# A change to a kernel

A Trainium2 kernel in Tile. Each change is traced through the code before it is run; then its result is given, and at the end why.

## The inputs

From the reference program:

~~~python
D_MODEL = 2048
BATCH = 1
SEQ = 256
DEPTH = 1
HEAD_DIM = 128
N_HEADS_A = 8
N_HEADS_B = 8
MIX_WIDTH = (N_HEADS_A + N_HEADS_B) * HEAD_DIM
KV_RANK = 256
IDX_HEADS = 16
IDX_DIM = 64
TOPK_MAX = 256
N_BUCKETS = 32
MAX_DISTANCE = 128
D_FF = 5632
CONV_WIDTH = 3
Q_BLOCK = 128
EPS = 1e-6
COL_SIZES = (
    N_HEADS_A * HEAD_DIM,
    KV_RANK,
    IDX_HEADS * IDX_DIM,
    IDX_DIM,
    IDX_HEADS,
    N_HEADS_B * HEAD_DIM,
    N_HEADS_B * HEAD_DIM,
    N_HEADS_B * HEAD_DIM,
    N_HEADS_B,
)
D_IN = sum(COL_SIZES)
kernel_name = 'hymba_dsa_fox_convffn_layer'
_drawn_inputs = setup_inputs
def setup_inputs(seed: int = 0) -> dict:
    key = jax.random.key(seed)
    ks = jax.random.split(key, 15)
    f32 = jnp.float32
    n = lambda k, s: jax.random.normal(k, s, f32)
    return {
        'x': n(ks[0], (BATCH, SEQ, D_MODEL)),
        'w_in': n(ks[1], (DEPTH, D_MODEL, D_IN)) * D_MODEL ** -0.5,
        'kv_norm_g': 1.0 + 0.02 * n(ks[2], (DEPTH, KV_RANK)),
        'w_uk': n(ks[3], (DEPTH, N_HEADS_A, HEAD_DIM, KV_RANK)) * KV_RANK ** -0.5,
        'w_uv': n(ks[4], (DEPTH, N_HEADS_A, KV_RANK, HEAD_DIM)) * KV_RANK ** -0.5,
        't5_table': 0.5 * n(ks[5], (N_BUCKETS, N_HEADS_A)),
        'fgate_b': 3.0 + 0.1 * n(ks[6], (DEPTH, N_HEADS_B)),
        'w_o': n(ks[7], (DEPTH, MIX_WIDTH, D_MODEL)) * MIX_WIDTH ** -0.5,
        'norm1_g': 1.0 + 0.02 * n(ks[8], (DEPTH, D_MODEL)),
        'norm2_g': 1.0 + 0.02 * n(ks[9], (DEPTH, D_MODEL)),
        'w_up': n(ks[10], (DEPTH, D_MODEL, 2 * D_FF)) * D_MODEL ** -0.5,
        'conv_w': 0.5 * n(ks[11], (DEPTH, CONV_WIDTH, 2 * D_FF)),
        'conv_b': 0.02 * n(ks[12], (DEPTH, 2 * D_FF)),
        'w_down': n(ks[13], (DEPTH, D_FF, D_MODEL)) * D_FF ** -0.5,
        'final_g': 1.0 + 0.02 * n(ks[14], (D_MODEL,)),
    }
def setup_inputs(seed=0):
    import zlib
    import numpy as np
    out = dict(_drawn_inputs(seed))
    spreads = {}
    factors = {'kv_norm_g': 8.0, 'fgate_b': 35.696, 'norm2_g': 4.828, 'conv_b': 4.455, 'final_g': 7.749}
    for name, (base, spread) in spreads.items():
        noise = np.random.default_rng([zlib.crc32(name.encode()), seed]).standard_normal(out[name].shape)
        drawn = base * np.exp(spread * noise) if base else spread * noise
        out[name] = __import__('jax').numpy.asarray(drawn.astype(out[name].dtype))
    for name, factor in factors.items():
        out[name] = (out[name] * factor).astype(out[name].dtype)
    return out
~~~

## The kernel

This version passes the check below.

~~~python
import math
from contextlib import ExitStack
import numpy as np
import concourse.bass as bass
import concourse.tile as tile
from concourse import mybir
from concourse._compat import with_exitstack
from concourse.masks import make_identity
F32 = mybir.dt.float32
F32R = mybir.dt.float32r
AF = mybir.ActivationFunctionType
ALU = mybir.AluOpType
T = 256
DM = 2048
KT = DM // 128
FF = 5632
FT = FF // 128
EPS = 1e-6
BIG = 1e30
HEADS = 8
NB, MAXD = 32, 128
G1, G2, GF, KVG, FB, CW, CB = 0, 16, 32, 48, 50, 51, 51 + 264
NVEC = CB + 88
NG = CW
RAW, WB, LOOK = 3, 4, 2
MANUAL = ("PE", "Activation", "DVE", "Pool")
@with_exitstack
def layer(ctx: ExitStack, tc: tile.TileContext, xT: bass.AP, vec: bass.AP, onehot: bass.AP,
          table: bass.AP, win: bass.AP, wkv: bass.AP, wo: bass.AP, wup: bass.AP, wdn: bass.AP,
          out: bass.AP):
    nc = tc.nc
    pe, act, dve, pool = nc.tensor, nc.scalar, nc.vector, nc.gpsimd
    PSUM = bass.MemoryType.PSUM
    const = ctx.enter_context(tc.tile_pool(name="const", bufs=1))
    wpool = ctx.enter_context(tc.tile_pool(name="weights", bufs=1))
    tmp = ctx.enter_context(tc.tile_pool(name="tmp", bufs=2))
    psa = ctx.enter_context(tc.tile_pool(name="psa", bufs=3, space=PSUM))
    psb = ctx.enter_context(tc.tile_pool(name="psb", bufs=5, space=PSUM))
    dram = ctx.enter_context(tc.tile_pool(name="dram", bufs=1, space=bass.MemoryType.DRAM))
    ctx.enter_context(tc.manual_schedule(engines={getattr(mybir.EngineType, e) for e in MANUAL}))
    def f32(ap):
        return ap.bitcast(F32)
    clock = [0.0]
    queue = []
    def step(job):
        try:
            job[0] = max(clock[0], job[0]) + next(job[1])
        except StopIteration:
            queue.remove(job)
    def due():
        return min(queue, key=lambda j: j[0])
    def tick(ns):
        clock[0] += ns
        while queue and due()[0] <= clock[0]:
            step(due())
    def later(gen, lag=0):
        job = [clock[0] + lag, gen]
        queue.append(job)
        return job
    def finish(*jobs):
        while any(j in queue for j in jobs):
            step(due())
    def wait(*jobs):
        while any(j in queue for j in jobs):
            yield 200
    vt = const.tile([128, NVEC], F32, name="vt")
    x_sb = const.tile([128, KT, T], F32, name="x_sb")
    xg = const.tile([128, KT, 2, T], F32R, name="xg")
    ident = const.tile([128, 128], F32, name="ident")
    ones = const.tile([128, 2], F32, name="ones")
    mhalf = const.tile([128, 2], F32, name="mhalf")
    dve.memset(ones, 1.0)
    act.activation(mhalf, ones, AF.Copy, scale=-0.5)
    def split(h, l, src, scale=None, n=T):
        if scale is None:
            act.activation(h, src, AF.Copy)
            yield 250 + n * 0.85
            dve.tensor_sub(l, src, f32(h))
        else:
            act.activation(h, src, AF.Copy, scale=scale)
            yield 250 + n * 0.85
            dve.scalar_tensor_tensor(l, src, scale, f32(h), op0=ALU.mult, op1=ALU.subtract)
        yield 200 + n * 1.1
    class Stream:
        def __init__(self):
            self.loads, self.pieces, self.split, self.loaded, self.taken = [], [], 0, 0, 0
            self.ready, self.jobs = [], []
        def add(self, src, n, before=None, cuts=None):
            for o in range(0, n, 1024):
                self.pieces.append((len(self.loads), o, min(1024, n - o), before))
            self.loads.append((src, n, cuts))
        def load(self, upto):
            while self.loaded <= min(upto, len(self.loads) - 1):
                src, n, cuts = self.loads[self.loaded]
                raw = wpool.tile([128, 2048], F32, name="raw", bufs=RAW)
                self.loads[self.loaded] = raw
                cuts = cuts or [(0, n, None)]
                for o, e, other in cuts:
                    if other:
                        other()
                    nc.sync.dma_start(raw[:, o:e], src[:, o:e])
                self.loaded += 1
        def prepare(self, upto):
            yield from wait(*self.jobs[:-1])
            while self.split <= min(upto, len(self.pieces) - 1):
                e, o, n, before = self.pieces[self.split]
                if o == 0:
                    self.load(e + RAW - 1)
                wh = wpool.tile([128, 1024], F32R, name="wh", bufs=WB)
                wl = wpool.tile([128, 1024], F32R, name="wl", bufs=WB)
                if before:
                    yield from before(o // 1024)
                raw = self.loads[e]
                for c in range(0, n, 512 if self.split < 2 else 1024):
                    m = min(512 if self.split < 2 else 1024, n - c)
                    yield from split(wh[:, c:c + m], wl[:, c:c + m], raw[:, o + c:o + c + m], n=m)
                self.ready.append((wh, wl))
                self.split += 1
        def take(self):
            self.jobs = self.jobs[-1:]
            self.jobs.append(later(self.prepare(self.taken + LOOK)))
            while len(self.ready) <= self.taken:
                step(due())
            self.taken += 1
            return self.ready[self.taken - 1]
    ws = Stream()
    def mac(acc, wh, wl, r, first, last):
        pe.matmul(acc, wh, r, start=first, stop=False, skip_group_check=True)
        pe.matmul(acc[:, 0], wl, r[:, 0], start=False, stop=last, skip_group_check=True)
    def evict(acc, out=None):
        t = tmp.tile([128, T], F32, name="ev_t")
        act.activation(t, acc[:, 1], AF.Copy)
        yield 550
        u = tmp.tile([128, T], F32, name="ev_u", bufs=3) if out is None else out
        dve.tensor_add(u, acc[:, 0], t)
        yield 500
        return u
    def proj(n, rhs):
        acc = psa.tile([128, 2, T], F32, name="acc")
        for k in range(n):
            if k % 8 == 0:
                wh, wl = ws.take()
            c = slice(k % 8 * 128, k % 8 * 128 + 128)
            mac(acc, wh[:, c], wl[:, c], rhs(k), k == 0, k == n - 1)
            tick(325)
        return acc
    def xrhs(k):
        return xg[:, k]
    def token_scale(sqsums, width):
        ps = psb.tile([128, 512], F32, name="att")
        for tt in range(2):
            for n, q in enumerate(sqsums):
                pe.matmul(ps[:, tt:tt + 1], q[:, tt * 128:tt * 128 + 128], ones[:, 0:1],
                          start=(n == 0), stop=(n == len(sqsums) - 1))
        yield 700
        v = tmp.tile([128, 2], F32, name="ts_v")
        dve.tensor_scalar(v, ps[:, 0:2], 1.0 / width, EPS, op0=ALU.mult, op1=ALU.add)
        yield 200
        r = tmp.tile([128, 2], F32, name="ts_r")
        e = tmp.tile([128, 2], F32, name="ts_e")
        pool.tensor_tensor(r, v, mhalf, op=ALU.pow)
        yield 850
        r2 = tmp.tile([128, 2], F32, name="ts_r2")
        dve.tensor_mul(e, r, r)
        dve.scalar_tensor_tensor(e, v, -0.5, e, op0=ALU.mult, op1=ALU.mult)
        dve.scalar_tensor_tensor(r2, e, 1.5, r, op0=ALU.add, op1=ALU.mult)
        yield 800
        return r2
    def along_free(r):
        ps = psb.tile([128, 512], F32, name="att")
        for tt in range(2):
            pe.matmul(ps[:, tt * 128:tt * 128 + 128], r[:, tt:tt + 1].to_broadcast([128, 128]), ident,
                      start=True, stop=True)
        yield 900
        return ps[:, :T]
    with ExitStack() as mctx:
        mixp = mctx.enter_context(tc.tile_pool(name="mixp", bufs=1))
        mix = mixp.tile([128, 16, 2, T], F32R, name="mix")
        with ExitStack() as actx:
            ap1 = actx.enter_context(tc.tile_pool(name="ap1", bufs=1))
            ap2 = actx.enter_context(tc.tile_pool(name="ap2", bufs=2))
            sq = ap1.tile([128, T], F32, name="sqsum")
            rs1 = ap1.tile([128, 2], F32, name="rs1")
            rb = ap1.tile([128, T], F32, name="rb")
            rbq = ap1.tile([128, T], F32, name="rbq")
            def squares(c):
                s4 = ap1.tile([128, 4, T], F32, name="s4", tag="e0")
                act.activation(s4, x_sb[:, 4 * c:4 * c + 4], AF.Square)
                yield 1200
                p4 = sq if c == 0 else tmp.tile([128, T], F32, name="p4", bufs=1)
                dve.tensor_reduce(p4, s4.rearrange("p k t -> p t k"), axis=mybir.AxisListType.X, op=ALU.add)
                yield 1300
                if c:
                    pool.tensor_add(sq, sq, p4)
                    yield 900
            def norm1():
                yield from wait(*sqjobs)
                r = yield from token_scale([sq], DM)
                dve.tensor_copy(rs1, r)
                ps = yield from along_free(r)
                act.activation(rb, ps, AF.Copy)
                act.activation(rbq, ps, AF.Copy, scale=128.0 ** -0.5)
                yield 900
            sqjobs = []
            def split_x(c):
                def before(n):
                    for k in (4 * c + 2 * n, 4 * c + 2 * n + 1):
                        yield from split(xg[:, k, 0], xg[:, k, 1], x_sb[:, k], vt[:, G1 + k:G1 + k + 1])
                    if n == 1:
                        sqjobs.append(later(squares(c), 800))
                return before
            def load_x(a, b):
                def go():
                    nc.sync.dma_start(x_sb[:, a:b], xT[:, a:b])
                    if a == 0:
                        nc.scalar.dma_start(vt[:, :NG], vec[:, :NG])
                return go
            ws.add(win[0], 2048, split_x(0), [(0, 512, load_x(0, 2)), (512, 1024, None), (1024, 2048, load_x(2, 4))])
            for c in range(1, 4):
                ws.add(win[c], 2048, split_x(c), [(0, 2048, load_x(4 * c, 4 * c + 4))])
            for n in range(4, 35):
                ws.add(win[n], 2048)
            ws.add(wkv[0], 1024)
            for pr in range(4):
                ws.add(win[35 + 2 * pr], 2048)
                if pr < 3:
                    ws.add(wkv[pr + 1], 1024)
                ws.add(win[36 + 2 * pr], 2048)
            for n in range(16):
                ws.add(wo[n], 2048)
            for n in range(88):
                ws.add(wup[n], 2048)
            for n in range(16):
                for c in (0, 2048, 4096):
                    m = min(2048, FF - c)
                    ws.add(wdn[n][:, c:c + m], m)
            ws.load(1)
            nc.scalar.dma_start(vt[:, NG:], vec[:, NG:])
            make_identity(nc, ident)
            accs = [psa.tile([128, 2, T], F32, name="acc") for _ in range(3)]
            accs.append(psb.tile([128, 2, T], F32, name="att"))
            s = ap1.tile([128, T], F32, name="s")
            kx = ap1.tile([128, 2, 2, T], F32R, name="kx")
            sm = ap1.tile([128, T], F32, name="sm")
            tm = ap1.tile([128, 2, 128], F32, name="tm")
            tn = ap1.tile([128, 2, 8], F32, name="tn")
            nhl = ap1.tile([128, 2, T], F32R, name="nhl")
            pool.memset(f32(kx), 0.0)
            pool.memset(sm, 0.0)
            def per_token():
                ps = psb.tile([128, 512], F32, name="att")
                for tt in range(2):
                    pe.transpose(ps[:, tt * 128:tt * 128 + 128], sm[:, tt * 128:tt * 128 + 128], ident)
                yield 700
                return ps[:, :256].rearrange("p (a c) -> p a c", a=2)
            def index_keys(acc):
                u = yield from evict(acc)
                yield from wait(n1)
                dve.tensor_mul(s, u, rb)
                yield 500
                dve.scalar_tensor_tensor(sm[64:80], s[64:80], 1.0 / 32.0, rb[64:80], op0=ALU.mult, op1=ALU.mult)
                yield from split(kx[0:64, 0, 0], kx[0:64, 1, 0], s[0:64])
                nc.sync.dma_start(f32(kx)[64:128, :, 1], f32(kx)[0:64, :, 0])
                ps = yield from per_token()
                act.activation(tm, ps, AF.Copy)
                yield 600
            def gates():
                yield from wait(mj)
                G = slice(96, 104)
                gw = ap1.tile([128, 5, T], F32, name="gw", tag="e0")
                z, ab, y, y2, pl = (gw[G, n] for n in range(5))
                e = ab
                P1, P2 = 1000, 900
                pool.tensor_scalar(z, s[G], vt[G, FB:FB + 1], None, op0=ALU.add)
                yield P1
                pool.tensor_scalar(y, z, -1.0, None, op0=ALU.mult)
                yield P1
                dve.tensor_tensor(ab, z, y, op=ALU.min)
                yield P2
                act.activation(e, ab, AF.Exp)
                yield 600
                pool.tensor_scalar(y2, e, 2.0, None, op0=ALU.add)
                yield P1
                dve.reciprocal(y, y2)
                yield 2500
                pool.tensor_mul(y, y, e)
                yield P2
                pool.tensor_mul(y2, y, y)
                yield P2
                pool.tensor_scalar(pl, y2, 2.0 / 17, 2.0 / 15, op0=ALU.mult, op1=ALU.add)
                yield P1
                for n in (13, 11, 9, 7, 5, 3, 1):
                    pool.tensor_mul(pl, pl, y2)
                    yield P2
                    pool.tensor_scalar(pl, pl, 2.0 / n, None, op0=ALU.add)
                    yield P1
                pool.tensor_mul(pl, pl, y)
                yield P2
                pool.tensor_scalar(z, z, -1.0, 0.0, op0=ALU.mult, op1=ALU.max)
                yield P1
                pool.tensor_add(pl, pl, z)
                pool.memset(ab, 1.0)
                yield P1
                dve.tensor_tensor_scan(sm[G], ab, pl, 0.0, ALU.mult, ALU.add)
                yield 900
                yield from split(nhl[:, 0], nhl[:, 1], sm)
                ps = yield from per_token()
                act.activation(tn, ps[:, :, 96:104], AF.Copy)
                yield 600
            av = ap1.tile([128, 4, T], F32, name="av", tag="e1")
            csq = [av[:, 2 + rt] for rt in range(2)]
            cT = ap1.tile([128, 2, 2, T], F32R, name="cT")
            def latent_half(rt, acc):
                u = yield from evict(acc)
                yield from wait(n1)
                dve.tensor_mul(av[:, rt], u, rb)
                yield 500
                act.activation(csq[rt], av[:, rt], AF.Square)
                yield 550
            def latent():
                yield from wait(*lj)
                r = yield from token_scale(csq, 256)
                rc = yield from along_free(r)
                for rt in range(2):
                    dve.scalar_tensor_tensor(av[:, rt], av[:, rt], vt[:, KVG + rt:KVG + rt + 1], rc,
                                             op0=ALU.mult, op1=ALU.mult)
                    yield 500
                for rt in range(2):
                    yield from split(cT[:, rt, 0], cT[:, rt, 1], av[:, rt])
            tdd = dram.tile([HEADS, 128, 384], F32, name="tdd")
            def t5():
                oh = ap2.tile([NB, 384], F32, name="oh", tag="p")
                nc.sync.dma_start(oh, onehot)
                tb = ap2.tile([NB, HEADS], F32, name="tb", tag="st")
                nc.sync.dma_start(tb, table)
                yield 10000
                ps = psb.tile([128, 512], F32, name="att")
                pe.matmul(ps[:HEADS, :384], tb, oh, start=True, stop=True)
                yield 1000
                td = ap2.tile([HEADS, 384], F32, name="td", tag="p")
                act.activation(td, ps[:HEADS, :384], AF.Copy)
                yield 1000
                nc.sync.dma_start(tdd[0:HEADS], td[:, None, :].to_broadcast([HEADS, 128, 384]))
            sc = ap1.tile([128, 384], F32, name="sc")
            def causal(t, fill):
                v = t[:, 128:384].rearrange("p (b j) -> p b j", b=2)
                pool.affine_select(v, v, pattern=[[0, 2], [-1, 128]], compare_op=ALU.is_ge, fill=fill,
                                   base=0, channel_multiplier=1)
            def query(acc, scale, box):
                u = yield from evict(acc)
                if scale is not None:
                    pool.tensor_mul(u, u, scale)
                    yield 850
                q = ap2.tile([128, 2, T], F32R, name="qk", bufs=4)
                yield from split(q[:, 0], q[:, 1], u)
                box.append(q)
            def index_scores(i, acc):
                box = []
                yield from query(acc, None, box)
                qi = box[0]
                yield from wait(mj)
                if i:
                    yield from wait(ij[i - 1])
                for tt in (1, 0):
                    nk = 128 + 128 * tt
                    d = psb.tile([128, 512], F32, name="att")
                    dv = d[:, :2 * nk].rearrange("p (a k) -> p a k", a=2)
                    ts = slice(tt * 128, tt * 128 + 128)
                    pe.matmul(dv, qi[:, 0, ts], kx[:, 0, :, :nk], start=True, stop=False)
                    pe.matmul(dv, qi[:, 0, ts], kx[:, 1, :, :nk], start=False, stop=False)
                    pe.matmul(dv, qi[:, 1, ts], kx[:, 0, :, :nk], start=False, stop=True)
                    yield 300 + 2.7 * nk
                    rl = ap2.tile([128, 512], F32, name="rl", tag="kk", bufs=4)
                    act.activation(rl[:, :2 * nk], d[:, :2 * nk], AF.Relu)
                    yield 350 + 1.7 * nk
                    o = sc[:, 0:256] if tt else sc[:, 256:384]
                    for a in range(2):
                        w = tm[:, tt, 64 + 2 * i + a:65 + 2 * i + a]
                        r = rl[:, a * nk:a * nk + nk]
                        if i == 0 and a == 0:
                            dve.tensor_scalar(o, r, w, None, op0=ALU.mult)
                        else:
                            dve.scalar_tensor_tensor(o, r, w, o, op0=ALU.mult, op1=ALU.add)
            wk = ap1.tile([128, 384], F32, name="wk")
            m8 = ap1.tile([128, 16], F32, name="m8")
            mb = ap1.tile([128, 384], F32, name="mb")
            def topk():
                yield from wait(*ij)
                yield 800
                causal(sc, -3e38)
                yield 1000
                for r in range(8):
                    for tt in (1, 0):
                        c = slice(0, 256) if tt else slice(256, 384)
                        src = wk if r else sc
                        dve.max(m8[:, tt * 8:tt * 8 + 8], src[:, c])
                        dve.match_replace(wk[:, c], m8[:, tt * 8:tt * 8 + 8], src[:, c], -3e38)
                        yield 1500
                dve.tensor_tensor(mb, wk, sc, op=ALU.is_equal)
                dve.tensor_scalar(mb, mb, -BIG, None, op0=ALU.mult)
            pts = []
            def head(q, k, comb, v, col, slot):
                lg = psb.tile([128, 512], F32, name="att")
                for tt in range(2):
                    ts = slice(tt * 128, tt * 128 + 128)
                    o = lg[:, tt * T:tt * T + T]
                    pe.matmul(o, q[:, 0, ts], k[:, 0], start=True, stop=False)
                    pe.matmul(o, q[:, 0, ts], k[:, 1], start=False, stop=False)
                    pe.matmul(o, q[:, 1, ts], k[:, 0], start=False, stop=True)
                yield 900
                p = ap2.tile([128, 384], F32, name="p")
                st = ap2.tile([128, 8], F32, name="st")
                parts = ((0, 256, 256, 0), (1, 0, 128, 256))
                for i, o, n, w in parts:
                    dve.tensor_tensor_reduce(out=p[:, w:w + n], in0=lg[:, o:o + n], in1=comb[:, w:w + n],
                                             op0=ALU.add, op1=ALU.min, scale=-1.0, scalar=3e38,
                                             accum_out=st[:, i:i + 1])
                yield 500
                for i, o, n, w in parts:
                    act.activation(p[:, w:w + n], p[:, w:w + n], AF.Exp, bias=st[:, i:i + 1], scale=-1.0,
                                   accum_out=st[:, 2 + i:3 + i])
                yield 1150
                dve.reciprocal(st[:, 4:6], st[:, 2:4])
                dve.tensor_scalar(p[:, 0:256], p[:, 0:256], st[:, 4:5], None, op0=ALU.mult)
                dve.tensor_scalar(p[:, 256:384], p[:, 256:384], st[:, 5:6], None, op0=ALU.mult)
                yield 900
                tp = psb.tile([128, 512], F32, name="att")
                for dst, s_ in ((128, 128), (256, 256), (384, 0)):
                    pe.transpose(tp[:, dst:dst + 128], p[:, s_:s_ + 128], ident)
                yield 950
                ph, pl_ = pts[slot % 2]
                yield from split(ph[:, 128:], pl_[:, 128:], tp[:, 128:], n=384)
                o = psb.tile([128, 512], F32, name="att")
                n = 0
                for kt, w in ((0, 256), (1, 0)):
                    for a, b in ((0, ph), (0, pl_), (1, ph)):
                        pe.matmul(o[:, :T], v[:, a, kt, col:col + 128], b[:, w:w + 256],
                                  start=(n == 0), stop=(n == 5))
                        n += 1
                yield 900
                yield from split(mix[:, slot, 0], mix[:, slot, 1], o[:, :T])
            def keys_values(wh, wl, box):
                wh, wl = (w.rearrange("p (a m c) -> p a m c", a=2, m=2) for w in (wh, wl))
                os_ = []
                for hh in range(2):
                    c = slice(hh * 128, hh * 128 + 128)
                    o = psb.tile([128, 512], F32, name="att")
                    n = 0
                    for rt in range(2):
                        for w, b in ((wh, 0), (wh, 1), (wl, 0)):
                            pe.matmul(o[:, :T], w[:, 0, rt, c], cT[:, rt, b], start=(n == 0), stop=(n == 5))
                            n += 1
                    yield 900
                    t = ap2.tile([128, 2, T], F32R, name="kk", tag="kk", bufs=4)
                    box.append(t)
                    yield from split(t[:, 0], t[:, 1], o[:, :T])
                o = psb.tile([128, 512], F32, name="att")
                for tt in range(2):
                    ts = slice(tt * 128, tt * 128 + 128)
                    n = 0
                    for rt in range(2):
                        for w, b in ((wh, 0), (wh, 1), (wl, 0)):
                            pe.matmul(o[:, tt * T:tt * T + T], cT[:, rt, b, ts], w[:, 1, rt, :],
                                      start=(n == 0), stop=(n == 5))
                            n += 1
                yield 1600
                v = ap2.tile([128, 2, 2, 256], F32R, name="v")
                box.append(v)
                yield from split(v[:, 0], v[:, 1], o.rearrange("p (a c) -> p a c", a=2), n=512)
            later(t5(), 6000)
            for c in range(4):
                if c < 3:
                    for n in range(2):
                        wh, wl = ws.take()
                        for j in range(2):
                            for f in range(4):
                                w = slice((4 * j + f) * 128, (4 * j + f) * 128 + 128)
                                k = 4 * c + 2 * n + j
                                mac(accs[f], wh[:, w], wl[:, w], xg[:, k], k == 0, False)
                                tick(325)
                else:
                    p = [ws.take(), ws.take()]
                    n1 = later(norm1())
                    for f in range(4):
                        for j in range(4):
                            wh, wl = p[j // 2]
                            w = slice((j % 2 * 4 + f) * 128, (j % 2 * 4 + f) * 128 + 128)
                            mac(accs[f], wh[:, w], wl[:, w], xg[:, 12 + j], False, j == 3)
                            tick(325)
                        if f == 0:
                            mj = later(index_keys(accs[0]))
                            later(gates(), 1000)
                        elif f == 3:
                            ij = [later(index_scores(0, accs[3]))]
                        else:
                            lj = (lj if f == 2 else []) + [later(latent_half(f - 1, accs[f]))]
            lat = later(latent(), 1000)
            identr = ap1.tile([128, 128], F32R, name="identr")
            act.activation(identr, ident, AF.Copy)
            for i in range(1, 8):
                ij.append(later(index_scores(i, proj(KT, xrhs))))
            tk = later(topk())
            def values(accs, v):
                for tt in range(2):
                    yield from split(v[:, 0, tt], v[:, 1, tt], accs[tt][:, 0], rs1[:, tt:tt + 1])
            def decay(cb, h):
                nk = psb.tile([128, 512], F32, name="att")
                sel = identr[:, 96 + h:97 + h].to_broadcast([128, 128])
                pe.matmul(nk[:, :T], sel, nhl[:, 0], start=True, stop=False)
                pe.matmul(nk[:, :T], sel, nhl[:, 1], start=False, stop=True)
                yield 500
                for tt, w, n in ((1, 0, 256), (0, 256, 128)):
                    dve.tensor_scalar(cb[:, w:w + n], nk[:, :n], tn[:, tt, h:h + 1], None, op0=ALU.subtract)
                yield 800
                causal(cb, -BIG)
            def head_b(acc, qbox, qjob, cb, djob, v, vjob, col, slot):
                box = []
                yield from query(acc, rb, box)
                yield from wait(qjob, djob, vjob)
                yield from head(qbox[0], box[0], cb, v, col, slot)
            for pr in range(4):
                accs = [psa.tile([128, 2, T], F32, name="acc") for _ in range(2)]
                for k in range(KT):
                    if k % 4 == 0:
                        wh, wl = ws.take()
                    c = slice(k % 4 * 256, k % 4 * 256 + 256)
                    for tt in range(2):
                        ts = slice(tt * 128, tt * 128 + 128)
                        a = accs[tt][:, 0]
                        pe.matmul(a, xg[:, k, 0, ts], wh[:, c], start=(k == 0), stop=False)
                        pe.matmul(a, xg[:, k, 0, ts], wl[:, c], start=False, stop=False)
                        pe.matmul(a, xg[:, k, 1, ts], wh[:, c], start=False, stop=(k == KT - 1))
                        tick(327)
                v = ap2.tile([128, 2, 2, 256], F32R, name="v")
                vjob = later(values(accs, v))
                if pr == 0:
                    for n in range(2):
                        hl = ap1.tile([128, 2, 512], F32R, name=f"pt{n}", tag=f"e{n}")
                        pool.memset(f32(hl)[:, :, :128], 0.0)
                        pts.append((hl[:, 0], hl[:, 1]))
                for hh in range(2):
                    h = 2 * pr + hh
                    cb = ap2.tile([128, 384], F32, name="comb")
                    djob = later(decay(cb, h), 1000)
                    acc = proj(KT, xrhs)
                    qbox = []
                    qjob = later(query(acc, rbq, qbox))
                    acc = proj(KT, xrhs)
                    later(head_b(acc, qbox, qjob, cb, djob, v, vjob, hh * 128, h))
            def bias(cb, h):
                for w, n, j in ((0, 256, 0), (256, 128, 128)):
                    nc.sync.dma_start(cb[:, w:w + n], bass.AP(
                        tensor=tdd.tensor, offset=tdd.offset + h * 128 * 384 + 127 + j, ap=[[383, 128], [1, n]]))
                yield 4000
                pool.tensor_add(cb, cb, mb)
            def head_a(acc, cb, bjob, kv, kvjob, hh, slot):
                box = []
                yield from query(acc, rbq, box)
                yield from wait(bjob, kvjob)
                yield from head(box[0], kv[hh], cb, kv[2], hh * 128, slot)
            finish(lat, tk)
            kv = []
            kvjob = later(keys_values(*ws.take(), kv))
            jobs = []
            for pr in range(4):
                for hh in range(2):
                    h = 2 * pr + hh
                    cb = ap2.tile([128, 384], F32, name="comb")
                    bjob = later(bias(cb, h))
                    acc = proj(KT, xrhs)
                    jobs.append(later(head_a(acc, cb, bjob, kv, kvjob, hh, 8 + h)))
                    if hh == 0 and pr < 3:
                        kv2 = []
                        kvjob2 = later(keys_values(*ws.take(), kv2), 2500)
                kv, kvjob = kv2, kvjob2
            wo_accs = [psa.tile([128, 2, T], F32, name="acc") for _ in range(2)]
            last = []
            for o in range(2):
                for k in range(14):
                    if k % 8 == 0:
                        wh, wl = ws.take()
                    c = slice(k % 8 * 128, k % 8 * 128 + 128)
                    if k > 7:
                        finish(jobs[k - 8])
                    mac(wo_accs[o], wh[:, c], wl[:, c], mix[:, k], k == 0, False)
                    tick(325)
                last.append((wh, wl))
            for k in (14, 15):
                finish(jobs[k - 8])
                for o, (wh, wl) in enumerate(last):
                    c = slice((k - 8) * 128, (k - 7) * 128)
                    mac(wo_accs[o], wh[:, c], wl[:, c], mix[:, k], False, k == 15)
                    tick(325)
        ssq = const.tile([128, T], F32, name="ssq")
        def residual(o, acc, up):
            u = yield from evict(acc)
            x = x_sb[:, o]
            dve.tensor_add(x, x, u)
            yield 500
            if up:
                yield from split(xg[:, o, 0], xg[:, o, 1], x, vt[:, G2 + o:G2 + o + 1])
            q = tmp.tile([128, T], F32, name="p4", bufs=1)
            act.activation(ssq if o == 0 else q, x, AF.Square)
            yield 550
            if o:
                pool.tensor_add(ssq, ssq, q)
                yield 850
            if not up:
                dve.tensor_scalar(x, x, vt[:, GF + o:GF + o + 1], None, op0=ALU.mult)
        xj = [later(residual(o, wo_accs[o], True), 200 * o) for o in range(2)]
        for o in range(2, 16):
            xj.append(later(residual(o, proj(KT, lambda k: mix[:, k]), True)))
    with ExitStack() as fctx:
        fp = fctx.enter_context(tc.tile_pool(name="fp", bufs=1))
        fw = fctx.enter_context(tc.tile_pool(name="fw", bufs=2))
        rb2 = fp.tile([128, T], F32, name="rb2")
        def norm2():
            yield from wait(*xj)
            r = yield from token_scale([ssq], DM)
            ps = yield from along_free(r)
            act.activation(rb2, ps, AF.Copy)
            yield 550
        n2 = later(norm2())
        g = fp.tile([128, FT, 2, T], F32R, name="g")
        us = [fp.tile([128, T + 2], F32, name=f"us{n}") for n in range(2)]
        for u in us:
            pool.memset(u[:, 0:2], 0.0)
        def conv(f, acc, gate):
            s_ = yield from evict(acc)
            yield from wait(n2)
            u = us[f % 2]
            pool.tensor_mul(u[:, 2:], s_, rb2)
            yield 850
            c = fw.tile([128, T], F32, name=f"conv{f % 2}", bufs=2 - f % 2)
            act.activation(c, u[:, 2:], AF.Identity, scale=vt[:, CW + 3 * f + 2:CW + 3 * f + 3],
                           bias=vt[:, CB + f:CB + f + 1])
            yield 550
            for j in (1, 0):
                dve.scalar_tensor_tensor(c, u[:, j:j + T], vt[:, CW + 3 * f + j:CW + 3 * f + j + 1], c,
                                         op0=ALU.mult, op1=ALU.add)
            yield 900
            if gate is None:
                act.activation(c, c, AF.Silu)
                yield 550
                boxes[f].append(c)
            else:
                gj, gbox = gate
                yield from wait(gj)
                pool.tensor_mul(c, gbox[0], c)
                yield 850
                yield from split(g[:, f // 2, 0], g[:, f // 2, 1], c)
        boxes = {}
        gj = []
        def hrhs(k):
            finish(xj[k])
            return xg[:, k]
        for i in range(FT):
            boxes[2 * i] = []
            gate = later(conv(2 * i, proj(KT, hrhs), None))
            gj.append(later(conv(2 * i + 1, proj(KT, hrhs), (gate, boxes[2 * i]))))
        def grhs(k):
            finish(gj[k])
            return g[:, k]
        oj = []
        for o in range(15):
            oj.append(later(residual(o, proj(FT, grhs), False)))
        acc = psa.tile([128, 2, T], F32, name="acc")[:, 0]
        for k in range(FT):
            if k % 8 == 0:
                wh, wl = ws.take()
            w = slice(k % 8 * 128, k % 8 * 128 + 128)
            pe.matmul(acc, wh[:, w], g[:, k, 0], start=(k == 0), stop=False)
            pe.matmul(acc, wh[:, w], g[:, k, 1], start=False, stop=False)
            pe.matmul(acc, wl[:, w], g[:, k, 0], start=False, stop=(k == FT - 1))
            tick(327)
        finish(*oj)
        x = x_sb[:, 15]
        dve.tensor_add(x, acc, x)
        q = tmp.tile([128, T], F32, name="p4", bufs=1)
        act.activation(q, x, AF.Square)
        box = []
        def norm3():
            r = yield from token_scale([ssq, q], DM)
            ps = yield from along_free(r)
            box.append(ps)
        n3 = later(norm3())
        dve.tensor_scalar(x, x, vt[:, GF + 15:GF + 16], None, op0=ALU.mult)
        finish(n3)
        rb3 = box[0]
        for a, b in ((0, 1), (1, 2), (2, 4), (4, 8), (8, 12), (12, 16)):
            dve.tensor_tensor(x_sb[:, a:b], rb3[:, None, :].to_broadcast([128, b - a, T]), x_sb[:, a:b], op=ALU.mult)
            nc.sync.dma_start(out[:, a:b], x_sb[:, a:b])
def _bucket(n):
    n = np.asarray(n)
    ex = NB // 2
    nf = np.maximum(n, 1).astype(np.float32)
    large = ex + (np.log(nf / np.float32(ex)) / np.float32(math.log(MAXD / ex))
                  * np.float32(NB - ex)).astype(np.int32)
    return np.where(n < ex, n, np.minimum(large, NB - 1))
def _layout(i):
    f = lambda n: np.asarray(i[n])
    asc = np.ascontiguousarray
    def tiles(w, n):
        k, c = w.shape
        return asc(w.reshape(k // 128, 128, c // n, n).transpose(2, 1, 0, 3).reshape(c // n, 128, k // 128 * n))
    def cols(v):
        return v.reshape(-1, 128).T
    w = f("w_in")[0]
    cut = np.cumsum([1024, 256, 1024, 64, 16, 1024, 1024, 1024])
    aq, akv, aiq, aik, aiw, bq, bk, bv, bf = np.split(w, cut, axis=1)
    misc = np.zeros((DM, 128), np.float32)
    misc[:, 0:64], misc[:, 64:80], misc[:, 96:104] = aik, aiw, bf
    bqt, bkt = tiles(bq, 128), tiles(bk, 128)
    bvt = tiles(bv, 256).reshape(4, 128, 2, 2048).transpose(0, 2, 1, 3)
    aiqt = tiles(aiq, 128)
    first = np.concatenate([tiles(misc, 128), tiles(akv, 128), aiqt[:1]])
    first = first.reshape(4, 128, 4, 4, 128).transpose(2, 1, 3, 0, 4).reshape(4, 128, 2048)
    parts = [first, aiqt[1:]]
    for p in range(4):
        parts += [bvt[p], bqt[2 * p:2 * p + 1], bkt[2 * p:2 * p + 1], bqt[2 * p + 1:2 * p + 2], bkt[2 * p + 1:2 * p + 2]]
    parts.append(tiles(aq, 128))
    win = asc(np.concatenate(parts))
    uk = f("w_uk")[0].reshape(4, 2, 128, 2, 128).transpose(0, 4, 3, 1, 2)
    uv = f("w_uv")[0].reshape(4, 2, 2, 128, 128).transpose(0, 3, 2, 1, 4)
    wkv = asc(np.stack([uk, uv], axis=2).reshape(4, 128, 1024))
    wo = f("w_o")[0]
    wo = tiles(np.concatenate([wo[1024:], wo[:1024]]), 128)
    def pairs(a):
        s = a.shape[:-1]
        return np.swapaxes(a.reshape(s + (2, FT, 128)), -3, -2).reshape(s + (2 * FF,))
    wup = tiles(pairs(f("w_up")[0]), 128)
    wdn = tiles(f("w_down")[0], 128)
    vec = np.zeros((128, NVEC), np.float32)
    vec[:, G1:G1 + 16], vec[:, G2:G2 + 16], vec[:, GF:GF + 16] = (
        cols(f("norm1_g")[0]), cols(f("norm2_g")[0]), cols(f("final_g")))
    vec[:, KVG:KVG + 2] = cols(f("kv_norm_g")[0])
    vec[96:104, FB] = f("fgate_b")[0]
    vec[:, CW:CW + 264] = pairs(f("conv_w")[0]).reshape(3, 88, 128).transpose(2, 1, 0).reshape(128, 264)
    vec[:, CB:CB + 88] = cols(pairs(f("conv_b")[0]))
    dist = np.maximum(255 - np.arange(384), 0)
    onehot = (np.arange(NB)[:, None] == _bucket(dist)[None]).astype(np.float32)
    xT = asc(f("x")[0].T.reshape(KT, 128, T).transpose(1, 0, 2))
    return {"xT": xT, "vec": vec, "onehot": onehot, "table": asc(f("t5_table")), "win": win, "wkv": wkv,
            "wo": wo, "wup": wup, "wdn": wdn}
def kernel(**inputs):
    import concourse.bacc as _bacc
    import concourse.tile as _tile
    from concourse.bass_utils import run_bass_kernel_spmd as _run
    arrays = _layout(inputs)
    nc = _bacc.Bacc("TRN2", target_bir_lowering=False, num_devices=1)
    args = [nc.dram_tensor(n, a.shape, mybir.dt.from_np(a.dtype), kind="ExternalInput").ap()
            for n, a in arrays.items()]
    args.append(nc.dram_tensor("out", (128, KT, T), F32, kind="ExternalOutput").ap())
    with _tile.TileContext(nc) as tc:
        layer(tc, *args)
    r = _run(nc, [arrays], core_ids=[0])
    got = r.results[0]["out"]
    return np.ascontiguousarray(got.transpose(2, 1, 0).reshape(1, T, DM))
~~~

## The check

Each version is built for the chip and then run in the instruction-level simulator with its race detector on. The run must end, and the outputs must be finite and agree with the reference within bounds. A version can fail by a data race, a semaphore race, a deadlock, NaN or inf, wrong values, a read of memory that it has not written, or a refusal by the build. The simulator fills memory that was never written with NaN and refuses most reads of bytes that still belong to an earlier tile. Tile gives a tile its slot at its first write; tiles of one tag take their slots in the order in which the code first writes them, while other ready work may be reordered; a deadlock over slots is found when the kernel is built.

## Change 1, to the kernel above

~~~diff
--- before.py
+++ after.py
@@ -44,7 +44,7 @@
     queue = []
     def step(job):
         try:
-            job[0] = max(clock[0], job[0]) + next(job[1])
+            job[0] += next(job[1])
         except StopIteration:
             queue.remove(job)
     def due():
@@ -53,13 +53,16 @@
         clock[0] += ns
         while queue and due()[0] <= clock[0]:
             step(due())
+    def advance():
+        clock[0] = max(clock[0], due()[0])
+        step(due())
     def later(gen, lag=0):
         job = [clock[0] + lag, gen]
         queue.append(job)
         return job
     def finish(*jobs):
         while any(j in queue for j in jobs):
-            step(due())
+            advance()
     def wait(*jobs):
         while any(j in queue for j in jobs):
             yield 200
@@ -83,8 +86,8 @@
         yield 200 + n * 1.1
     class Stream:
         def __init__(self):
-            self.loads, self.pieces, self.split, self.loaded, self.taken = [], [], 0, 0, 0
-            self.ready, self.jobs = [], []
+            self.loads, self.pieces, self.loaded, self.taken = [], [], 0, 0
+            self.ready = {}
         def add(self, src, n, before=None, cuts=None):
             for o in range(0, n, 1024):
                 self.pieces.append((len(self.loads), o, min(1024, n - o), before))
@@ -100,29 +103,31 @@
                         other()
                     nc.sync.dma_start(raw[:, o:e], src[:, o:e])
                 self.loaded += 1
-        def prepare(self, upto):
-            yield from wait(*self.jobs[:-1])
-            while self.split <= min(upto, len(self.pieces) - 1):
-                e, o, n, before = self.pieces[self.split]
-                if o == 0:
-                    self.load(e + RAW - 1)
-                wh = wpool.tile([128, 1024], F32R, name="wh", bufs=WB)
-                wl = wpool.tile([128, 1024], F32R, name="wl", bufs=WB)
-                if before:
-                    yield from before(o // 1024)
-                raw = self.loads[e]
-                for c in range(0, n, 512 if self.split < 2 else 1024):
-                    m = min(512 if self.split < 2 else 1024, n - c)
-                    yield from split(wh[:, c:c + m], wl[:, c:c + m], raw[:, o + c:o + c + m], n=m)
-                self.ready.append((wh, wl))
-                self.split += 1
+        def prepare(self, i):
+            e, o, n, before = self.pieces[i]
+            if o == 0:
+                self.load(e + RAW - 1)
+            wh = wpool.tile([128, 1024], F32R, name="wh", bufs=WB)
+            wl = wpool.tile([128, 1024], F32R, name="wl", bufs=WB)
+            if before:
+                yield from before(o // 1024)
+            raw = self.loads[e]
+            m = 512 if i < 2 else n
+            for c in range(0, n, m):
+                act.activation(wh[:, c:c + m], raw[:, o + c:o + c + m], AF.Copy)
+            yield 300 + n * 0.85
+            for c in range(0, n, m):
+                dve.tensor_sub(wl[:, c:c + m], raw[:, o + c:o + c + m], f32(wh)[:, c:c + m])
+            self.ready[i] = (wh, wl)
         def take(self):
-            self.jobs = self.jobs[-1:]
-            self.jobs.append(later(self.prepare(self.taken + LOOK)))
-            while len(self.ready) <= self.taken:
-                step(due())
+            i = self.taken
             self.taken += 1
-            return self.ready[self.taken - 1]
+            for n in range(LOOK + 1) if i == 0 else [LOOK]:
+                if i + n < len(self.pieces):
+                    later(self.prepare(i + n), 100 * n)
+            while i not in self.ready:
+                advance()
+            return self.ready.pop(i)
     ws = Stream()
     def mac(acc, wh, wl, r, first, last):
         pe.matmul(acc, wh, r, start=first, stop=False, skip_group_check=True)
~~~

### Trace

1. Hunks, in order.
- `step`: a job's time becomes `job[0] += next(job[1])`, with no clamp to `clock[0]`.
- `advance`/`finish`: forced stepping now moves `clock[0]` up to the due job.
- `Stream.__init__`: `split` and `jobs` go, and `ready` becomes a dict.
- `prepare(i)`: one job per piece, with the `wait(*self.jobs[:-1])` chain removed. It touches tags `raw` (3), `wh`/`wl` (4 each), and `xg` and `x_sb` through `before`.
- `take`: queues pieces 0, 1, 2 at the first call, later piece `i + 2` with lag 200, and pops `ready[i]`.

2. Shapes and operands. `m = 512 if i < 2 else n` covers 1024 columns as two halves or one run; the final `wdn` piece has n = 512. Each `dve.tensor_sub` reads bytes that `act.activation` wrote in the same job's earlier step. `ready[i]` is set only after both writes have been traced, so no matmul precedes its weights. All operands are in SBUF and legal.

3. Could `raw` be missing or overwritten? Job 0 (t = 0) calls `load(2)`. Job 2 (t = 200, e = 1) calls `load(3)` before pieces 0 and 1 have traced their reads of raw 0. The fourth `raw` tile gets its slot at its first write, which waits for raw 0's release, and that release covers every accessor. SP is not in `MANUAL`, and the readers need only `x_sb`, `vt` and raw DMAs traced earlier. Piece 4 needs raw 2, which job 0 loaded. No cycle here.

4. Can `wh` be first written out of order? Initially the three jobs reach their `wh` writes at 1898, 1998 and 2098. Piece 7 writes `wh` 2098 after take(5), while piece 8 starts at least 2800 after it. Two takes at one time tie at lag 200, and `min` picks the earlier queued. The order is kept.

5. Do four `wh` slots suffice? A kv piece j is read until about 2500 + 1849 + 1849 = 6198 after its take. The write of j+4 comes near 2800, when j+1 has had its last matmul traced; live are j, j+2, j+3, j+4. The write of j+5 near 5400 leaves j, j+3, j+4, j+5. For `last` in the wo loop, the first output's second piece, the second output's second piece and two prepared ones make four. With slots taken from a free pool this closes.

6. The clock has changed meaning, so jobs that depended on stepping running ahead of it need timing. The candidate is `ev_u`, `bufs=3`: at c = 3, `index_keys`, two `latent_half` jobs and `index_scores(0)` each call `evict`. The first three then hold `u` across `yield from wait(n1)`. Is `n1` finished before the fourth `ev_u` is written?

7. The new schedule to that point. A piece with `before` takes two splits, 2 × 949 = 1898, then 300 + 870 = 1170, in all 3068. take(0) returns at 3068, and eight macs take 2600. Then take(1) is at 5668, take(2) 8268, take(3) 10868, take(4) 13468, take(5) 16068, take(6) 18668. Pieces 1 to 6 are ready in time: piece 6 starts at 13668 and ends at 16736.
Piece 7 starts at 16268, finishes `before` at 18166 and is ready at 19336. So take(7) advances the clock to 19336, where `n1 = later(norm1())` is queued.

8. `squares(3)` is queued when piece 7's job resumes after `before`, at the tick that sets the clock to 18343, for 19143. Its yields of 1200, 1300 and 900 end it at 22543. `norm1` polls from 19336 in steps of 200 and passes at 22736. Then `token_scale` takes 700 + 200 + 850 + 800, to 25286; `along_free` takes 900, to 26186; the final 900 ends `n1` at 27086. No `dve.tensor_mul(..., u, rb)` can be traced earlier.

9. The holders. Each f takes four macs, 1300. The `evict` jobs start at 20636, 21936, 23236 and 24536, and each writes `u` on DVE 550 later: 21186, 22486, 23786, 25086. The first three fill all three `ev_u` slots. The fourth, in `index_scores(0)`, is traced at 25086, while the first reader that could release a slot is traced after 27086.

10. Does a line close that? DVE is in `MANUAL = ("PE", "Activation", "DVE", "Pool")` under `tc.manual_schedule`, so its instructions keep the traced order. The fourth `tensor_add` needs a slot; slots are freed by the three multiplications by `rb`; these stand behind it on DVE. That is a cycle. ScalarE cannot help, since the only readers of those `u` tiles are those DVE multiplications.

11. Did the old order have this cycle? There, `take` stepped jobs without moving the clock, and serialized prepares (about 4344 per piece against 2600 of macs) ran far ahead of it. `squares(3)`, queued at clock + 800, therefore finished inside the forced stepping before take(7) returned. `n1` then needed about 4350 from the start of the f loop, against 5750 for the fourth write. The multiplications came first.

12. Could the numbers shift enough? The shortfall is 27086 against 25086. Tick granularity is 325, and the times come from fixed yields, so the trace order is deterministic. `proj` for i = 1 does not change it: piece 8 was queued at take(6) and is ready, so `take` forces no stall.

13. Weighing. Raw slots, weight slots and operand rules close. The `ev_u` cycle occurs on every build if the manual engines keep traced order, and it is met before any simulation. The remaining doubt is how strictly `manual_schedule` holds DVE to that order, as its code is not printed. The forecast is a deadlock over slots, found at build time.

Verdict before the run: it deadlocks (chance of passing: 10 in 100).

### Result

The version deadlocked.

~~~text
DeadlockException: Deadlock detected!
Tile ev_u_411 (needed by I-412, InstTensorTensor from kernel.py::140) is waiting for a slot of tag 'ev_u' (without tag= or offset=, a tile's tag is its name) of pool 'tmp' (bufs=3); all of that tag's slots are held by ev_u_354, ev_u_367, ev_u_387.
Tile raw_489 (needed by I-490, InstDMACopy from kernel.py::104) is waiting for a slot of tag 'raw' (without tag= or offset=, a tile's tag is its name) of pool 'weights' (bufs=3); all of that tag's slots are held by raw_267, raw_325, raw_404.
If the tiles on a line above must be live at the same time, raise bufs= for their tag or give some of them another tag.
  line 759, in kernel: with _tile.TileContext(nc) as tc:
~~~

## Trying a fix

Steps 9 and 10 found this: `ev_u_354`, `ev_u_367` and `ev_u_387` are the three held `u` tiles, and `ev_u_411` is the fourth, for `index_scores(0)`, whose `tensor_add` is I-412. The `raw_489` line is likely a follower. Evicting latent halves into `av` supplies slots without new space.

~~~diff
--- before.py
+++ after.py
@@ -317,5 +317,5 @@
             cT = ap1.tile([128, 2, 2, T], F32R, name="cT")
             def latent_half(rt, acc):
-                u = yield from evict(acc)
+                u = yield from evict(acc, av[:, rt])
                 yield from wait(n1)
                 dve.tensor_mul(av[:, rt], u, rb)
~~~

Before the multiplications by `rb`, only `index_keys` and `index_scores(0)` now hold `ev_u`, two of three slots. Each latent half is scaled in place in `av`, whose `e1` slot has no earlier tile and is freed by `latent` long before `pt1`. Space is unchanged. The recounted `acc`, `att`, `qk`, `comb`, `kk`, `v` and weight slots close; the remaining risk is a second cycle among them that the first one hid. Chance of passing: 85 in 100.

The patched version passed the check.

The run confirms that the build now ends and that the outputs agree with the reference; the patched version was not run on a chip. The patch cures the fault for the check: both latent halves leave `ev_u`, and it gives up neither an overlap nor a part of the change. It does not show which of the halves had to move. `index_keys` still holds one `ev_u` tile across `wait(n1)` and could evict into `s`.

## Why change 1 failed

The rule: on a manually ordered engine, a tile's first write must not stand ahead of the reads that have to free its slot. It comes from the traced order that `MANUAL` gives DVE, together with slots that are released only after their last use. The passing kernel had the same `evict` calls. There `take` stepped jobs without moving the clock, so `squares(3)` finished before `n1` was queued, and the multiplications by `rb` came first.

On a chip. The build stops while the instructions are being ordered, so no program exists and nothing reaches a chip.

The trace in hindsight. The forecast was right, by the real cause. Steps 8 to 10 decided it, and their numbers hold when recounted, as do 3068 per prepared piece, the takes at 5668 to 18668, and in step 11 the 4345 per old piece (the trace's "about") and the 5750 for the fourth write. Step 11's 4350 for `n1` is false: it is only the sum of the yields, while the old `step` first raised each job's time to the clock, which moves in ticks of 325, so `n1` ended near 5450. The multiplications still came first, by a much smaller margin than the step gives. Step 10 rested on how strictly `manual_schedule` keeps DVE order, whose code is not printed. The deadlock supports that strict order, the doubt left open in step 13, and so does the pass once the latent halves left the tag. Step 5's free-pool slots also rest on unseen builder code; the message names no `wh` or `wl` tag, and the patched version built with four slots of each.

To carry over. When a change alters how the job clock advances on manually ordered engines, count, for each rotating tag, how many tiles are held across a `wait` and whether the next tile's first write is traced before the reads that free them.
